# A change to a kernel

A Trainium2 kernel in raw Bass. Each change is traced through the code before it is run; then its result is given, and at the end why.

## The inputs

From the reference program:

~~~python
D_MODEL = 1024
BATCH = 1
SEQ = 1024
DEPTH = 1
DEC_BATCH = 1
DEC_SEQ = 64
PAST_LEN = 128
CHUNK = 64
HEAD_DIM = 64
MIX_WIDTH = D_MODEL
W_A = MIX_WIDTH // 2
W_B = MIX_WIDTH - W_A
H_A = W_A // HEAD_DIM
H_B = W_B // HEAD_DIM
N_PREV_CHUNKS = 8
BAND_CHUNKS = N_PREV_CHUNKS + 1
BAND_PAST = N_PREV_CHUNKS * CHUNK
REL_CLIP = 128
N_REL = 2 * REL_CLIP + 1
Q_BLOCK = 128
N_GROUPS = 4
EXPERTS_PER_GROUP = 8
N_EXPERTS = N_GROUPS * EXPERTS_PER_GROUP
TOP_K_IN_GROUP = 2
D_EXPERT = D_MODEL // 4
IN_COLS = 3 * W_A + H_A + 3 * W_B
SPLITS = (W_A, 2 * W_A, 3 * W_A, 3 * W_A + H_A, 3 * W_A + H_A + W_B, 3 * W_A + H_A + 2 * W_B)
N_MOD = 6
RMS_EPS = 1e-6
ATTN_SCALE = HEAD_DIM ** -0.5
FORGET_BIAS_INIT = 3.0
kernel_name = 'hymba_fox_chunkband_hmoe_stream_step'
~~~

## The kernel

This version passes the check below. Parts that the changes do not touch are left out, as marked.

~~~python
from contextlib import ExitStack
import concourse.bass as bass
from concourse import mybir
F32 = mybir.dt.float32
F32R = mybir.dt.float32r
I32 = mybir.dt.int32
ALU = mybir.AluOpType
ACT = mybir.ActivationFunctionType
AX = mybir.AxisListType
P = 128
D = 1024
NC = D // P
SEQ, DEC, PAST = 1024, 64, 128
NT = SEQ // P
TOK = SEQ + DEC
HD = 64
PAIRS = 4
UNITS = 2 * (NT + 1)
KEYS = SEQ + PAST + DEC
BAND_TILES = 5
BAND = BAND_TILES * P
# ... lines 22 to 47 stand in the diff
HELD = 4
def rows_of(t):
    return DEC if isinstance(t, int) and t == NT else P
def cond_of(t):
    return 1 if isinstance(t, int) and t == NT else 0
def alone(eng, sem, value, waited):
    eng.wait_ge(sem, value)
    eng.sem_inc(waited, 1)
def ahead(i, j, m):
    return (j + m) % 2, i + (j + m) // 2
def rep(ap, dim, n):
    a = ap.unsqueeze(dim)
    shape = list(a.shape)
    shape[dim] = n
    return a.to_broadcast(shape)
class Scope:
# ... lines 64 to 66 left out
    def sb(self, name, shape, dt=F32):
        return self.ctx.enter_context(self.nc.sbuf_tensor(f"{self.name}_{name}_sb", shape, dt))
    def ps(self, name, shape, dt=F32):
        return self.ctx.enter_context(self.nc.psum_tensor(f"{self.name}_{name}_ps", shape, dt))
    def sem(self, name):
        self.sems.append(self.ctx.enter_context(self.nc.semaphore(f"{self.name}_{name}_sem")))
        return self.sems[-1]
class Own:
    def __init__(self, eng, sem, base=0):
        self.eng, self.sem, self.base, self.n = eng, sem, base, 0
    def __call__(self, ins, wait=True):
        ins.then_inc(self.sem, 1)
        self.n += 1
        if wait:
            self.eng.wait_ge(self.sem, self.base + self.n)
def build(nc, a, o):
    with ExitStack() as ctx:
        keep = Scope(nc, ctx, "keep")
        consts = keep.sb("consts", [P, K_END])
# ... lines 86 to 96 stand in the diff
            yrows=nc.dram_tensor("expert_rows", (2 * TOK, D), F32, kind="Internal").ap(),
        )
        with ExitStack() as attention:
            hT = [attention.enter_context(nc.sbuf_tensor(f"hT_{n}", [P, NC, TOK], F32R)) for n in ("hi", "lo")]
# ... lines 101 to 107 left out
            k["w_ld"], k["w_split"] = w_scope.sem("ld"), w_scope.sem("split")
            for group in ("fox", "band"):
                with ExitStack() as c:
# ... lines 111 to 116 stand in the diff
                experts(nc, Scope(nc, c2, "moe"), a, k)
            with ExitStack() as c2:
                finish(nc, Scope(nc, c2, "fin"), a, o, k, g2)
def modulation_rows(pe, w, sc, out):
    parts = P // GROUP
    for kc in range(NC):
        first = GROUP * (kc % parts)
        ins = pe.matmul(out[first:first + GROUP, :], sc[:, kc, :], w[:, kc, :], start=(kc < parts), stop=(kc >= NC - parts))
    return ins
def modulate_in(nc, s, a, o, k, hT):
    consts, vecs, mod = k["consts"], k["vecs"], k["mod"]
# ... lines 128 to 149 left out
    mod_ps = s.ps("mod", [P, 512])
    f_ps = s.ps("f", [P, 3 * 512])
    mod_rows = [s.sb(f"mod_rows{j}", [P, 512]) for j in range(2)]
    vec_ld, c_ld, wf_ld = s.sem("vec_ld"), s.sem("c_ld"), s.sem("wf_ld")
# ... lines 154 to 159 left out
    xT_ready, xT_out_act, xT_out_dve = s.sem("xT_ready"), s.sem("xT_out_act"), s.sem("xT_out_dve")
# ... lines 161 to 165 left out
    xp, xs = a["x_prompt"][0], a["x_sample"][0]
    block = s.ctx.enter_context(nc.Block())
# ... lines 168 to 174 stand in the diff
            load_half(n)
        sp.dma_start(w_f[:, :, :], a["w_f"]).then_inc(wf_ld, 16)
# ... lines 177 to 215 left out
        def load(t, j):
            r = rows_of(t)
            src = xs if r == DEC else xp[bass.ds(t * P, P), :]
            act.dma_start(x[j][0:r, :], src).then_inc(x_ld[j], 16)
        for t in range(2):
            load(t, t)
        own = Own(act, own_act)
# ... lines 223 to 262 left out
        ident = consts[:, K_ID:K_ID + P]
# ... lines 264 to 315 left out
        own = Own(dve, own_dve)
# ... lines 317 to 358 left out
        one = consts[0:8, K_ONES:K_ONES + 1]
# ... lines 360 to 369 left out
    first = max(0, t - BAND_TILES + 1) if group == "band" else 0
    return [(b * P, P, b) for b in range(first, t + 1)]
def attend(nc, s, group, a, o, k, hT, w):
    fox = group == "fox"
    consts, rows_all, waited = k["consts"], k["rows_all"], k["waited"]
    g = 0 if fox else 1
    ident = consts[:, K_ID:K_ID + P]
    h_hi, h_lo = hT
    most = SEQ if fox else BAND
    kv = s.sb("kv", [P, NT + 1, 2, P])
    cache = s.sb("cache", [P, 2, P])
    twice = s.sb("twice", [P, 2, 2, 2, HD])
    q_both = s.sb("q_both", [P, 2, TOK], F32R)
# ... lines 383 to 389 stand in the diff
    rden = s.sb("rden", [P, UNITS])
    if fox:
        bias = s.sb("forget", [P, 2, KEYS])
        ident_r = s.sb("ident_r", [P, P], F32R)
        causal_r = s.sb("causal_r", [P, P], F32R)
# ... lines 395 to 397 left out
    pT_ps = s.ps("pT", [P, NT, P])
    o_ps = [s.ps(f"o{j}", [P, 512]) for j in range(2)]
    banks = [s_ps[n // 2][:, 512 * (n % 2):512 * (n % 2) + 512] for n in range(4)]
    slot = [t % 4 for t in range(NT)] + [1]
    w_ld, w_split = k["w_ld"], k["w_split"]
    cache_ld, bias_ld = s.sem("cache_ld"), s.sem("bias_ld")
    bias_set = None if fox else s.sem("bias_set")
    rows_ready, kv_out, q_twice, k_twice = s.sem("rows_ready"), s.sem("kv_out"), s.sem("q_twice"), s.sem("k_twice")
    T_ready, hi_done, lo_done = s.sem("T_ready"), s.sem("hi_done"), s.sem("lo_done")
    s_ready, max_done, exp_done = s.sem("s_ready"), s.sem("max_done"), s.sem("exp_done")
# ... lines 408 to 413 stand in the diff
    units = [(ORDER[u // 2], u % 2) for u in range(UNITS)]
    keys = [unit_keys(group, t) for t, _ in units]
    chunks = [[(b, min(b + 4, len(kb))) for b in range(0, len(kb), 4)] for kb in keys]
    chunk0 = [sum(len(c) for c in chunks[:u]) for u in range(UNITS + 1)]
    @block.sync
    def _(sp):
# ... lines 420 to 425 left out
        def store_rows(i):
            t0 = 0 if fox else NT - o["k_b_prompt"].shape[0] // P
            for n, name in enumerate(("k", "v")):
                dst = o[f"{name}_{'a' if fox else 'b'}_prompt"][:, bass.ds(i * P, P)]
                sp.dma_start(dst.rearrange("(t p) n -> p t n", p=P), kv[:, t0:NT, n, :]).then_inc(stored, 16)
                dst = o[f"{name}_{'a' if fox else 'b'}_sample"][:, bass.ds(i * P, P)]
                sp.dma_start(dst, kv[0:DEC, NT, n, :]).then_inc(stored, 16)
        if fox:
            load_w(0)
# ... lines 435 to 442 stand in the diff
                sp.dma_start(cache[:, n, :], a[f"cache_{name}_{'a' if fox else 'b'}"][:, bass.ds(i * P, P)])\
                  .then_inc(cache_ld, 16)
            sp.wait_ge(kv_out, TILES * (i + 1))
# ... lines 446 to 486 left out
    def _(pe):
        with pe.Fori(0, PAIRS) as i:
# ... lines 489 to 535 left out
            def transpose(u):
                (t, h), kb = units[u], keys[u]
                r = rows_of(t)
                alone(pe, exp_done, UNITS * i + u + 1, waited)
                for b0, b1 in chunks[u]:
                    for b in range(b0, b1):
# ... lines 542 to 559 stand in the diff
                r = rows_of(ORDER[at])
                alone(pe, oT_out, TILES * i + at + 1, waited)
                pe.transpose(o_ps[at % 2][0:r, P:2 * P], oT[:, 0:r], ident).then_inc(back_ready, 1)
# ... lines 563 to 573 left out
            for u in range(UNITS):
                if u:
                    alone(pe, pT_out, chunk0[UNITS] * i + chunk0[u], waited)
# ... lines 577 to 587 stand in the diff
        if fox:
            for m in range(2):
                kc = slice(4 * m, 4 * m + 4)
                dve.wait_ge(w_split, 2 * m + 1)
                dve.tensor_tensor(w["lo"][:, kc, :], w["raw"][:, :, :], w["hi"][:, kc, :], ALU.subtract).then_inc(w_split, 1)
        with dve.Fori(0, PAIRS) as i:
# ... lines 594 to 608 left out
            def row_max(u):
                (t, h), kb = units[u], keys[u]
                r, n = rows_of(t), sum(b[1] for b in kb)
                alone(dve, s_ready, UNITS * i + u + 1, waited)
                j0 = kb[0][0] if fox else ((BAND_TILES - 1) * P - PAST if t == NT else BAND - n)
                dve.tensor_tensor_reduce(probs[u % 2][0:r, 0:n], s_ps[u % 2][0:r, 0:n], bias[0:r, h, j0:j0 + n],
                                         -SCALE, BIG, ALU.add, ALU.min, nmax[0:r, u:u + 1]).then_inc(max_done, 1)
# ... lines 616 to 630 stand in the diff
            if not fox:
                dve.tensor_scalar(bias[:, :, :], bias[:, :, :], 1.0 / SCALE, None, ALU.mult).then_inc(bias_set, 1)
                alone(dve, bias_set, i + 1, waited)
                dve.memset(bias[P // 2:P, :, 0:HD], NEG)
                dve.memset(bias[0:P // 2, :, BAND - HD:BAND], NEG).then_inc(masks_set, 1)
# ... lines 636 to 652 left out
    def _(act):
        if fox:
            for m in range(2):
# ... lines 656 to 662 stand in the diff
                act.wait_ge(kv_out, TILES * i + t + 1)
                act.wait_ge(T_ready, TS * i + t)
# ... lines 665 to 667 left out
            def upper(t):
# ... lines 669 to 674 left out
                act.activation(k_hi[:, :, k0:k0 + r], bank[:, 2:4, :], ACT.Copy).then_inc(hi_done, 1)
            def exp(u):
                r, n = rows_of(units[u][0]), sum(b[1] for b in keys[u])
                act.wait_ge(max_done, UNITS * i + u + 1)
                act.activation(probs[u % 2][0:r, 0:n], probs[u % 2][0:r, 0:n], ACT.Exp, bias=nmax[0:r, u:u + 1],
# ... lines 680 to 686 stand in the diff
                r = rows_of(t)
                act.wait_ge(back_ready, TILES * i + at + 1)
                act.wait_ge(rden_done, UNITS * i + 2 * at + 2)
                for h in range(2):
                    ins = act.activation(rows_all[0:r, t, bass.ds(i * P + (512 * g + HD * h), HD)],
                                         o_ps[at % 2][0:r, P + HD * h:P + HD * h + HD], ACT.Copy,
                                         scale=rden[0:r, 2 * at + h:2 * at + h + 1])
# ... lines 694 to 711 left out
def mix_out(nc, s, a, o, k, g2):
    consts, vecs, mod, rows_all, table = k["consts"], k["vecs"], k["mod"], k["rows_all"], k["table"]
    waited = k["waited"]
    ident = consts[:, K_ID:K_ID + P]
    ones = consts[:, K_ONES:K_ONES + P]
# ... lines 717 to 722 stand in the diff
    x = s.sb("x", [P, D])
    osq = s.sb("osq", [P, D])
    hs, hr = s.sb("head_ms", [P, 16]), s.sb("head_rstd", [P, 16])
    on = s.sb("on", [P, D])
# ... lines 727 to 730 left out
    h2 = s.sb("h2", [P, D])
# ... lines 732 to 747 left out
    picked = s.sb("picked", [P, NE])
    before = s.sb("before", [P, NE])
    slot = s.sb("slot", [P, NE])
    junk = s.sb("junk", [P, NE])
    slot_f = s.sb("slot_f", [P, 2])
# ... lines 753 to 765 stand in the diff
    ld, gate_cols, gate_ready, gate_out = s.sem("ld"), s.sem("gate_cols"), s.sem("gate_ready"), s.sem("gate_out")
    half_set, scaled, zeroed = s.sem("half_set"), s.sem("scaled"), s.sem("zeroed")
    osq_done, hms_done, hr_done, on_ready = s.sem("osq_done"), s.sem("hms_done"), s.sem("hr_done"), s.sem("on_ready")
    oT_ready, oT_out, y_ready, y_used = s.sem("oT_ready"), s.sem("oT_out"), s.sem("y_ready"), s.sem("y_used")
    x_ld, x1_done, xsq_done, ms_done, rstd_done = (s.sem(n) for n in ("x_ld", "x1_done", "xsq_done", "ms_done", "rstd_done"))
    scaled_h2, h2_ready, h2_stored = s.sem("scaled_h2"), s.sem("h2_ready"), s.sem("h2_stored")
# ... lines 772 to 777 stand in the diff
    GATES = [(G1, g1), (SH2, sh2), (SC2, a2), (G2, g2)]
    LOOP = range(0, NT - 3)
    def over_steps(eng, step):
# ... lines 781 to 788 left out
    def tile_rows(t, r):
        return rows_all[0:r, bass.ds(t, 1), :].rearrange("p a n -> p (a n)")
    @block.sync
    def _(sp):
# ... lines 793 to 798 stand in the diff
                r = rows_of(t)
                sp.wait_ge(x1_done, t)
                sp.dma_start(x[0:r, :], xs if r == DEC else xp[bass.ds(t * P, P), :]).then_inc(x_ld, 16)
# ... lines 802 to 839 left out
    def _(pe):
        pe.wait_ge(gate_cols, 1)
        for n, (sec, _) in enumerate(GATES):
            for cond in range(2):
                m = 2 * n + cond
                dst = (oT_ps, h2T_ps)[m % 2]
                if m >= 2:
                    pe.wait_ge(gate_out, m - 1)
                for c in range(NC):
                    col = a2col[:, c, cond:cond + 1] if sec == SC2 else mod[:, sec, c, cond:cond + 1]
                    ins = pe.matmul(dst[:, c, :], col.to_broadcast([P, P]), ident, start=True, stop=True)
# ... lines 851 to 857 stand in the diff
            for c in range(NC):
                ins = pe.transpose(oT_ps[:, c, 0:r], on[0:r, c * P:(c + 1) * P], ident[0:r, 0:r])
# ... lines 860 to 881 left out
            ins.then_inc(lg_ready, 1)
        def positions(t):
# ... lines 884 to 890 stand in the diff
                transpose_h(n)
# ... lines 892 to 898 left out
                positions(n)
# ... lines 900 to 905 stand in the diff
            _, dst = GATES[m // 2]
            src = (oT_ps, h2T_ps)[m % 2]
            act.wait_ge(gate_ready, m + 1)
            act.activation(dst[:, m % 2, :], src[:, :, :].rearrange("p c n -> p (c n)"), ACT.Copy).then_inc(gate_out, 1)
# ... lines 910 to 934 left out
    @block.vector
# ... lines 936 to 942 stand in the diff
        dve.tensor_copy(tok[:, :, :], consts[:, K_TOK:K_TOK + 4].rearrange("p (a b) -> p a b", a=2)).then_inc(w_own, 1)
# ... lines 944 to 1024 left out
        def step(n):
# ... lines 1026 to 1033 left out
                normalise_o(n + 3)
            if live(n):
# ... lines 1036 to 1068 stand in the diff
    hidden = s.sb("hidden", [P, DE])
    hT = s.sb("hT", [P, 2, P])
    y = [s.sb(f"y{j}", [P, D]) for j in range(2)]
    xT_ps = s.ps("xT", [P, NC, P])
# ... lines 1073 to 1246 stand in the diff
    ya = s.sb("ya", [P, NT + 1, D])
    yb = [s.sb(f"yb{j}", [P, D]) for j in range(2)]
# ... lines 1249 to 1256 left out
        s.sem(n) for n in ("summed", "gated", "x_done", "sq_done", "ms_done", "rstd_done", "out_ready"))
# ... lines 1258 to 1274 left out
        def load(t, j):
            r = rows_of(t)
            sp.dma_start(tile_rows(ya, t), k["yrows"][bass.ds(t * P, r), :]).then_inc(y_ld[j], 16)
            sp.dma_start(yb[j][0:r, :], k["yrows"][bass.ds(t * P + TOK, r), :]).then_inc(y_ld[j], 16)
# ... lines 1279 to 1313 left out
    def _(dve):
# ... lines 1315 to 1321 left out
        def normalise(t, j, nth):
            r = rows_of(t)
            dve.wait_ge(sq_done, t + 1)
            dve.tensor_scalar(ms[0:r, j:j + 1], ms[0:r, j:j + 1], 1.0 / D, EPS, ALU.mult, ALU.add).then_inc(ms_done, 1)
            dve.wait_ge(rstd_done, t + 1)
            dve.scalar_tensor_tensor(tile_rows(ya, t), tile_rows(ya, t), rstd[0:r, j:j + 1], norm[0:r, :],
                                     ALU.mult, ALU.mult).then_inc(out_ready, 1)
# ... lines 1329 to 1335 stand in the diff
    c[:, K_BEFORE:K_BEFORE + P] = i < j
    c[:, K_ONES:K_ONES + P] = 1.0
# ... lines 1338 to 1345 stand in the diff
def kernel(**inputs):
    import numpy as np
# ... lines 1348 to 1359 left out
    vecs = np.concatenate([
        rows(c2).reshape(P, 16), by_partition(x["b_ada"][0]), by_partition(x["norm_mix"][0]),
        by_partition(np.concatenate([x["onorm_a"][0], x["onorm_b"][0]])), by_partition(x["norm_ffn"][0])], 1)
# ... lines 1363 to 1402 left out
~~~

## The check

Each version is built for the chip and then run in the instruction-level simulator with its race detector on. The run must end, and the outputs must be finite and agree with the reference within bounds. A version can fail by a data race, a semaphore race, a deadlock, NaN or inf, wrong values, a read of memory that it has not written, or a refusal by the build. The simulator fills memory that was never written with NaN and refuses most reads of bytes that still belong to an earlier tile.

## Change 1, to the kernel above

~~~diff
--- before.py
+++ after.py
@@ -22,26 +22,31 @@
 NG, EPG, NE = 4, 8, 32
 NR = NG + NE
 DE = 256
-NBLK = (2 * TOK + NE * (P - 1)) // P
-REGION = 9 * P
+BLOCK = 64
+NBLK = (2 * TOK + NE * (BLOCK - 1)) // BLOCK
+ROUNDS = (NBLK + 3) // 4
+QUADS = (ROUNDS + 1) // 2
+REGION = TOK
 DUMMY = NE * REGION
 LISTS = DUMMY + P
-TABLE = NBLK + 4
+SLOTS = 3
+T_START, T_EXPERT, T_SLOT, T_NEED, T_HELD, T_FREE, T_ROUNDS, T_LOADS = 0, 2 * P, 3 * P, 4 * P, 5 * P, 6 * P, 7 * P, 7 * P + 1
+TABLE = 7 * P + 2
 SCALE = HD ** -0.5
 EPS = 1e-6
 NEG = -1e30 / SCALE
 FAR = 1 << 20
 BIG = 1e38
 V_C, V_BADA, V_NMIX, V_ONORM, V_NFFN, V_END = 0, 16, 64, 72, 80, 88
-K_ID, K_CAUSAL, K_BEFORE, K_ONES = 0, P, 2 * P, 3 * P
-K_PRIG = 4 * P
+K_ID, K_ONES = 0, P
+K_PRIG = 2 * P
 K_PRIE = K_PRIG + NG
 K_BASE = K_PRIE + NE
-K_THR = K_BASE + NE
-K_BLK = K_THR + 9
-K_TOK = K_BLK + TABLE
+K_TOK = K_BASE + NE
 K_SUM = K_TOK + 4
 K_END = K_SUM + 2
+K_CAUSAL, K_BEFORE = K_END, K_END + P
+K_ALL = K_END + 2 * P
 SH1, SC1, G1, SH2, SC2, G2 = range(6)
 HALVES = 12
 GROUP = 32
@@ -86,11 +91,10 @@
         vecs = keep.sb("vecs", [P, V_END])
         mod = keep.sb("mod", [P, 6, NC, 2])
         rows_all = keep.sb("rows_all", [P, NT + 1, D])
-        table = keep.sb("table", [1, 2 + 2 * TABLE], I32)
         waited = keep.sem("waited")
         k = dict(
             waited=waited,
-            consts=consts, vecs=vecs, mod=mod, rows_all=rows_all, table=table,
+            consts=consts, vecs=vecs, mod=mod, rows_all=rows_all,
             forget=nc.dram_tensor("forget_bias", (8, KEYS), F32, kind="Internal").ap(),
             h2=nc.dram_tensor("h2_rows", (TOK, D), F32, kind="Internal").ap(),
             lists=nc.dram_tensor("lists", (LISTS, 4), I32, kind="Internal").ap(),
@@ -111,6 +115,7 @@
                     attend(nc, Scope(nc, c, group), group, a, o, k, hT, w)
         with ExitStack() as c:
             g2 = c.enter_context(nc.sbuf_tensor("gate2_rows", [P, 2, D], F32))
+            k["table"] = c.enter_context(nc.sbuf_tensor("block_table", [1, TABLE], I32))
             with ExitStack() as c2:
                 mix_out(nc, Scope(nc, c2, "mix"), a, o, k, g2)
             with ExitStack() as c2:
@@ -168,7 +173,7 @@
     @block.sync
     def _(sp):
         sp.dma_start(vecs[:, :], a["vecs"]).then_inc(vec_ld, 16)
-        sp.dma_start(consts[:, :], a["consts"]).then_inc(c_ld, 16)
+        sp.dma_start(consts[:, :], a["consts"][:, 0:K_END]).then_inc(c_ld, 16)
         def load_half(n):
             sp.dma_start(w_ada[n % HELD][:, :, :], a["w_ada"][n]).then_inc(w_ld[n % HELD], 16)
         for n in range(HELD):
@@ -383,7 +388,7 @@
     k_hi = s.sb("k_hi", [P, 2, KEYS], F32R)
     k_lo = s.sb("k_lo", [P, 2, KEYS], F32R)
     probs = [s.sb(f"probs{j}", [P, most]) for j in range(2)]
-    pT = [s.sb(f"pT{j}", [P, most // P, P]) for j in range(2)]
+    pT = [s.sb(f"pT{j}", [P, most // P, P]) for j in range(3)]
     oT = s.sb("oT", [P, P])
     nmax = s.sb("nmax", [P, UNITS])
     denom = s.sb("denom", [P, UNITS])
@@ -408,6 +413,7 @@
     pT_ready, pT_out, o_ready, oT_out, back_ready, rden_done, o_out = (
         s.sem(n) for n in ("pT_ready", "pT_out", "o_ready", "oT_out", "back_ready", "rden_done", "o_out"))
     stored, masks_set = s.sem("stored"), s.sem("masks_set")
+    causal_ld = s.sem("causal_ld") if fox else None
     block = s.ctx.enter_context(nc.Block())
     TILES, TS = NT + 1, NT + 2
     ORDER = [0, 4, 1, 5, 2, 6, 3, 7, NT]
@@ -435,8 +441,8 @@
             for sem in k["past"]:
                 sp.sem_clear(sem)
         with sp.Fori(0, PAIRS) as i:
-            sp.wait_ge(o_ready, UNITS * i)
-            sp.wait_ge(max_done, UNITS * i)
+            alone(sp, o_ready, TILES * i, waited)
+            alone(sp, max_done, UNITS * i, waited)
             src = k["forget"][bass.ds(2 * i, 2), :] if fox else None
             sp.dma_start(bias[:, :, :], rep(src, 0, P) if fox else a["rel"][:, bass.ds(2 * i, 2), :]).then_inc(bias_ld, 16)
             for n, name in enumerate(("k", "v")):
@@ -542,18 +548,18 @@
                         m = kb[b][1]
                         ins = pe.transpose(pT_ps[0:m, b, 0:r], probs[u % 2][0:r, b * P:b * P + m], ident[0:r, 0:r])
                     ins.then_inc(pT_ready, 1)
-            def values(u):
-                (t, h), kb = units[u], keys[u]
+            def values(at):
+                u = 2 * at
+                kb = keys[u]
+                t = ORDER[at]
                 r = rows_of(t)
-                at = u // 2
-                if at >= 2 and h == 0:
+                if at >= 2:
                     alone(pe, o_out, TILES * i + at - 1, waited)
-                for n, (b0, b1) in enumerate(chunks[u]):
-                    alone(pe, pT_out, chunk0[UNITS] * i + chunk0[u] + n + 1, waited)
-                    for b in range(b0, b1):
-                        _, m, vt = kb[b]
+                alone(pe, pT_out, chunk0[UNITS] * i + chunk0[u + 2], waited)
+                for b, (_, m, vt) in enumerate(kb):
+                    for h in range(2):
                         v = cache[0:m, 1, HD * h:HD * h + HD] if vt == "cache" else kv[0:m, vt, 1, HD * h:HD * h + HD]
-                        ins = pe.matmul(o_ps[at % 2][HD * h:HD * h + HD, 0:r], v, pT[u % 2][0:m, b, 0:r],
+                        ins = pe.matmul(o_ps[at % 2][HD * h:HD * h + HD, 0:r], v, pT[(u + h) % 3][0:m, b, 0:r],
                                         start=(b == 0), stop=(b == len(kb) - 1))
                 ins.then_inc(o_ready, 1)
             def to_rows(at):
@@ -577,11 +583,11 @@
                 transpose(u)
                 if u + 2 < UNITS:
                     scores(u + 2)
-                if u:
-                    values(u - 1)
+                if u % 2 == 0 and u >= 2:
+                    values(u // 2 - 1)
                 if u % 2 == 1 and u >= 3:
                     to_rows(u // 2 - 1)
-            values(UNITS - 1)
+            values(TILES - 1)
             to_rows(TILES - 1)
     @block.vector
     def _(dve):
@@ -616,15 +622,15 @@
             def move_pT(u):
                 (t, h), kb = units[u], keys[u]
                 r = rows_of(t)
-                if u >= 2:
-                    alone(dve, o_ready, UNITS * i + u - 1, waited)
+                if u >= 3:
+                    alone(dve, o_ready, TILES * i + (u - 3) // 2 + 1, waited)
                 for n, (b0, b1) in enumerate(chunks[u]):
                     dve.wait_ge(pT_ready, chunk0[UNITS] * i + chunk0[u] + n + 1)
                     if t == NT:
-                        dve.tensor_copy(pT[u % 2][:, 0, 0:r], pT_ps[:, 0, 0:r])
-                        ins = dve.tensor_copy(pT[u % 2][0:DEC, 1, 0:r], pT_ps[0:DEC, 1, 0:r])
+                        dve.tensor_copy(pT[u % 3][:, 0, 0:r], pT_ps[:, 0, 0:r])
+                        ins = dve.tensor_copy(pT[u % 3][0:DEC, 1, 0:r], pT_ps[0:DEC, 1, 0:r])
                     else:
-                        ins = dve.tensor_copy(pT[u % 2][:, b0:b1, :], pT_ps[:, b0:b1, :])
+                        ins = dve.tensor_copy(pT[u % 3][:, b0:b1, :], pT_ps[:, b0:b1, :])
                     ins.then_inc(pT_out, 1)
                 dve.reciprocal(rden[0:r, u:u + 1], denom[0:r, u:u + 1]).then_inc(rden_done, 1)
             alone(dve, bias_ld, 16 * (i + 1), waited)
@@ -656,7 +662,9 @@
                 act.wait_ge(w_ld, 16 * (m + 1))
                 act.activation(w["hi"][:, 4 * m:4 * m + 4, :], w["raw"][:, :, :], ACT.Copy).then_inc(w_split, 1)
             act.activation(ident_r[:, :], ident, ACT.Copy).then_inc(masks_set, 1)
-            act.activation(causal_r[:, :], consts[:, K_CAUSAL:K_CAUSAL + P], ACT.Copy).then_inc(masks_set, 1)
+            act.dma_start(probs[0][:, 0:P], a["consts"][:, K_CAUSAL:K_CAUSAL + P]).then_inc(causal_ld, 16)
+            act.wait_ge(causal_ld, 16)
+            act.activation(causal_r[:, :], probs[0][:, 0:P], ACT.Copy).then_inc(masks_set, 1)
         with act.Fori(0, PAIRS) as i:
             def q_rows(t):
                 r = rows_of(t)
@@ -680,7 +688,7 @@
                                scale=-1.0, accum_out=denom[0:r, u:u + 1]).then_inc(exp_done, 1)
             def columns_out(at):
                 r = rows_of(ORDER[at])
-                act.wait_ge(o_ready, UNITS * i + 2 * at + 2)
+                act.wait_ge(o_ready, TILES * i + at + 1)
                 act.activation(oT[:, 0:r], o_ps[at % 2][:, 0:r], ACT.Copy).then_inc(oT_out, 1)
             def rows_out(at):
                 t = ORDER[at]
@@ -717,6 +725,7 @@
     w_out = s.sb("w_out", [P, NC, D])
     w_r = s.sb("w_r", [P, NC, NR])
     b_r = s.sb("b_r", [P, NR])
+    earlier = s.sb("earlier", [P, P])
     g1, sh2, a2 = (s.sb(n, [P, 2, D]) for n in ("gate1_rows", "shift2_rows", "scale2_rows"))
     a2col = s.sb("a2col", [P, NC, 2])
     half = s.sb("minus_half", [P, 2 * NG * 2])
@@ -753,13 +762,12 @@
     slot_i = s.sb("slot_i", [P, 2], I32)
     tok = s.sb("tok", [P, 2, 2])
     entry = s.sb("entry", [P, 2, 4], I32)
-    cnt = s.sb("cnt", [1, NE])
-    need = s.sb("need", [1, NE, 9])
-    nb, cb = s.sb("nb", [1, NE]), s.sb("cb", [1, NE])
-    done = s.sb("done", [1, TABLE, NE])
-    eb, bb, start = s.sb("eb", [1, TABLE]), s.sb("bb", [1, TABLE]), s.sb("start", [1, TABLE])
-    pairs = s.sb("pairs", [1, NBLK // 2])
-    steps = s.sb("steps", [1, 1])
+    nb_i, half_i, rounds_i = s.sb("nb_i", [P, NE], I32), s.sb("half_i", [P, 1], I32), s.sb("rounds_i", [P, 1], I32)
+    nb = s.sb("nb", [P, 2, NE])
+    first, some, ended, rank = (s.sb(n, [P, 2 * NE]) for n in ("first", "some", "ended", "rank"))
+    done, spare = s.sb("done", [P, 2 * NE]), s.sb("spare", [P, 2 * NE])
+    steps, beyond, at, passed, over, place = (s.sb(n, [P, 1]) for n in ("steps", "beyond", "at", "passed", "over", "place"))
+    cols = s.sb("cols", [P, 9])
     oT_ps, h2T_ps = s.ps("oT", [P, NC, P]), s.ps("h2T", [P, NC, P])
     y_ps = s.ps("y", [P, D])
     lg_ps, pos_ps = s.ps("lg", [P, 512]), s.ps("pos", [P, 512])
@@ -772,6 +780,7 @@
     h2T_ready, h2T_out, lg_ready, lg_used = s.sem("h2T_ready"), s.sem("h2T_out"), s.sem("lg_ready"), s.sem("lg_used")
     dg_done, eg_done, dv_done, ev_done = s.sem("dg_done"), s.sem("eg_done"), s.sem("dv_done"), s.sem("ev_done")
     picked_done, pos_ready, slots_done, listed = (s.sem(n) for n in ("picked_done", "pos_ready", "slots_done", "listed"))
+    cols_done, table_ready = s.sem("cols_done"), s.sem("table_ready")
     cnt_ready, own_dve, w_own, g_own = s.sem("cnt_ready"), s.sem("own_dve"), s.sem("w_own"), s.sem("g_own")
     xp, xs = a["x_prompt"][0], a["x_sample"][0]
     block = s.ctx.enter_context(nc.Block())
@@ -793,6 +802,7 @@
         sp.dma_start(w_out[:, :, :], a["w_out"]).then_inc(ld, 16)
         sp.dma_start(w_r[:, :, :], a["w_r"]).then_inc(ld, 16)
         sp.dma_start(b_r[:, :], rep(a["b_r"], 0, P)).then_inc(ld, 16)
+        sp.dma_start(earlier[:, :], a["consts"][:, K_BEFORE:K_BEFORE + P]).then_inc(ld, 16)
         def step(n):
             t = n + 1
             if live(t):
@@ -851,7 +861,7 @@
                 ins.then_inc(gate_ready, 1)
         pe.wait_ge(gate_out, 2 * len(GATES))
         pe.wait_ge(scaled, NC)
-        pe.wait_ge(ld, 48)
+        pe.wait_ge(ld, 64)
         def transpose_o(t):
             r = rows_of(t)
             pe.wait_ge(on_ready, t + 1)
@@ -884,7 +894,7 @@
             r = rows_of(t)
             pe.wait_ge(picked_done, t + 1)
             pe.wait_ge(slots_done, t)
-            pe.matmul(pos_ps[0:r, 0:NE], consts[0:r, K_BEFORE:K_BEFORE + r], picked[0:r, :], start=True, stop=False)
+            pe.matmul(pos_ps[0:r, 0:NE], earlier[0:r, 0:r], picked[0:r, :], start=True, stop=False)
             pe.matmul(pos_ps[0:r, 0:NE], ones[:, 0:r], before[:, :], start=False, stop=True).then_inc(pos_ready, 1)
         def step(n):
             if live(n):
@@ -900,6 +910,12 @@
         over_steps(pe, step)
         pe.wait_ge(slots_done, NT + 1)
         pe.matmul(pos_ps[:, 64:64 + NE], ones, before[:, :], start=True, stop=True).then_inc(cnt_ready, 1)
+        pe.wait_ge(cols_done, 1)
+        for n in range(7):
+            pe.matmul(y_ps[0:1, n * P:(n + 1) * P], cols[:, n:n + 1], ident, start=True, stop=True)
+        for n in range(2):
+            ins = pe.matmul(y_ps[0:1, 7 * P + n:7 * P + n + 1], cols[:, 7 + n:8 + n], ident[:, 0:1], start=True, stop=True)
+        ins.then_inc(table_ready, 1)
     @block.scalar
     def _(act):
         for m in range(2 * len(GATES)):
@@ -936,7 +952,7 @@
     def _(dve):
         dve.scalar_tensor_tensor(a2col[:, :, :], mod[:, SC2, :, :], 1.0, rep(vecs[:, V_NFFN:V_NFFN + 8], 2, 2),
                                  ALU.add, ALU.mult).then_inc(gate_cols, 1)
-        dve.wait_ge(ld, 48)
+        dve.wait_ge(ld, 64)
         for c in range(NC):
             dve.tensor_scalar(w_out[:, c, :], w_out[:, c, :], vecs[:, V_ONORM + c:V_ONORM + c + 1], None, ALU.mult)\
                .then_inc(scaled, 1)
@@ -1036,33 +1052,70 @@
                 pick(n)
         over_steps(dve, step)
         dve.wait_ge(slots_done, NT + 1)
+        index = consts[:, K_TOK:K_TOK + 1]
         own = Own(dve, g_own)
         dve.wait_ge(cnt_ready, 1)
-        own(dve.tensor_copy(cnt[:, :], pos_ps[0:1, 64:64 + NE]))
-        own(dve.tensor_tensor(need[:, :, :], rep(cnt[:, :], 2, 9), rep(consts[0:1, K_THR:K_THR + 9], 1, NE), ALU.is_gt))
-        own(dve.tensor_reduce(nb[:, :], need[:, :, :], AX.X, ALU.add))
-        own(dve.tensor_tensor_scan(cb[:, :], ones[0:1, 0:NE], nb[:, :], 0.0, ALU.mult, ALU.add))
-        blk = consts[0:1, K_BLK:K_BLK + TABLE]
-        own(dve.tensor_tensor(done[:, :, :], rep(cb[:, :], 1, TABLE), rep(blk, 2, NE), ALU.is_le))
-        own(dve.tensor_reduce(eb[:, :], done[:, :, :], AX.X, ALU.add))
-        own(dve.tensor_tensor(done[:, :, :], done[:, :, :], rep(nb[:, :], 1, TABLE), ALU.mult))
-        own(dve.tensor_reduce(bb[:, :], done[:, :, :], AX.X, ALU.add))
-        own(dve.tensor_tensor(bb[:, :], blk, bb[:, :], ALU.subtract))
-        own(dve.tensor_scalar(bb[:, :], bb[:, :], float(P), None, ALU.mult))
-        own(dve.scalar_tensor_tensor(start[:, :], eb[:, :], float(REGION), bb[:, :], ALU.mult, ALU.add))
-        own(dve.tensor_scalar(table[:, 2 + TABLE:2 + 2 * TABLE], start[:, :], float(DUMMY), None, ALU.min))
-        own(dve.tensor_scalar(table[:, 2:2 + TABLE], eb[:, :], float(NE - 1), None, ALU.min))
-        even = consts[0:1, K_BLK:K_BLK + NBLK].rearrange("p (n two) -> p n two", two=2)[:, :, 0]
-        own(dve.tensor_scalar(pairs[:, :], even, cb[:, NE - 1:NE], None, ALU.is_lt))
-        own(dve.tensor_reduce(steps[:, :], pairs[:, :], AX.X, ALU.add))
-        own(dve.tensor_copy(table[:, 0:1], steps[:, :]))
+        cnt = pos_ps[:, 64:64 + NE]
+        one = ones[:, 0:2 * NE]
+        own(dve.tensor_scalar(nb_i[:, :], cnt, float(BLOCK - 1), None, ALU.add))
+        own(dve.tensor_scalar(nb_i[:, :], nb_i[:, :], 6, None, ALU.logical_shift_right))
+        own(dve.tensor_copy(nb[:, 1, :], nb_i[:, :]))
+        own(dve.scalar_tensor_tensor(nb[:, 0, :], nb[:, 1, :], 1.0, nb[:, 1, :], ALU.is_gt, ALU.mult))
+        own(dve.tensor_tensor(nb[:, 1, :], nb[:, 1, :], nb[:, 0, :], ALU.subtract))
+        blocks = nb[:, :, :].rearrange("p a n -> p (a n)")
+        own(dve.tensor_scalar(some[:, :], blocks, 0.0, None, ALU.is_gt))
+        own(dve.tensor_tensor_scan(ended[:, :], one, blocks, 0.0, ALU.mult, ALU.add))
+        own(dve.tensor_tensor_scan(rank[:, :], one, some[:, :], 0.0, ALU.mult, ALU.add))
+        own(dve.tensor_tensor(first[:, :], ended[:, :], blocks, ALU.subtract))
+        total = ended[:, 2 * NE - 1:2 * NE]
+        own(dve.tensor_scalar(half_i[:, :], total, 1.0, None, ALU.add))
+        own(dve.tensor_scalar(half_i[:, :], half_i[:, :], 1, None, ALU.logical_shift_right))
+        own(dve.tensor_copy(steps[:, :], half_i[:, :]))
+        own(dve.tensor_scalar(rounds_i[:, :], steps[:, :], 1.0, None, ALU.add))
+        own(dve.tensor_scalar(rounds_i[:, :], rounds_i[:, :], 1, None, ALU.logical_shift_right))
+        own(dve.tensor_copy(cols[:, 7:8], rounds_i[:, :]))
+        own(dve.scalar_tensor_tensor(spare[:, :], first[:, :], steps[:, 0:1], some[:, :], ALU.is_lt, ALU.mult))
+        own(dve.tensor_reduce(cols[:, 8:9], spare[:, :], AX.X, ALU.add))
+        own(dve.tensor_scalar(beyond[:, :], index, steps[:, 0:1], float(P), ALU.is_ge, ALU.mult))
+        for lane in range(2):
+            own(dve.tensor_tensor(place[:, :], index, (beyond, steps)[lane][:, :], ALU.add))
+            own(dve.tensor_scalar(done[:, :], ended[:, :], place[:, 0:1], None, ALU.is_le))
+            own(dve.tensor_reduce(at[:, :], done[:, :], AX.X, ALU.add))
+            own(dve.tensor_tensor_reduce(spare[:, :], done[:, :], blocks, 1.0, 0.0, ALU.mult, ALU.add, passed[:, :]))
+            own(dve.tensor_tensor(passed[:, :], place[:, :], passed[:, :], ALU.subtract))
+            own(dve.tensor_scalar(passed[:, :], passed[:, :], float(BLOCK), None, ALU.mult))
+            own(dve.tensor_scalar(over[:, :], at[:, :], float(NE), -float(NE), ALU.is_ge, ALU.mult))
+            own(dve.tensor_tensor(at[:, :], at[:, :], over[:, :], ALU.add))
+            own(dve.scalar_tensor_tensor(passed[:, :], at[:, :], float(REGION), passed[:, :], ALU.mult, ALU.add))
+            own(dve.tensor_scalar(cols[:, lane:lane + 1], passed[:, :], float(DUMMY), None, ALU.min))
+            if lane == 1:
+                own(dve.tensor_scalar(cols[:, 2:3], at[:, :], float(NE - 1), None, ALU.min))
+            else:
+                own(dve.tensor_tensor_reduce(spare[:, :], done[:, :], some[:, :], 1.0, 0.0, ALU.mult, ALU.add, place[:, :]))
+                own(dve.tensor_scalar(place[:, :], place[:, :], 1.0, None, ALU.add))
+                own(dve.tensor_tensor(cols[:, 4:5], place[:, :], cols[:, 8:9], ALU.min))
+                own(dve.tensor_scalar(place[:, :], cols[:, 4:5], -1.0, None, ALU.add))
+                own(dve.tensor_scalar(half_i[:, :], place[:, :], 86.0, None, ALU.mult))
+                own(dve.tensor_scalar(half_i[:, :], half_i[:, :], 8, None, ALU.logical_shift_right))
+                own(dve.tensor_copy(over[:, :], half_i[:, :]))
+                own(dve.scalar_tensor_tensor(cols[:, 3:4], over[:, :], -float(SLOTS), place[:, :], ALU.mult, ALU.add))
+        own(dve.tensor_scalar(done[:, :], rank[:, :], index, None, ALU.is_le))
+        own(dve.tensor_reduce(at[:, :], done[:, :], AX.X, ALU.add))
+        own(dve.tensor_scalar(over[:, :], at[:, :], float(NE), -float(NE), ALU.is_ge, ALU.mult))
+        own(dve.tensor_tensor(at[:, :], at[:, :], over[:, :], ALU.add))
+        own(dve.tensor_scalar(cols[:, 5:6], at[:, :], float(NE - 1), None, ALU.min))
+        own(dve.tensor_scalar(done[:, :], rank[:, :], -1.0, index, ALU.add, ALU.is_le))
+        own(dve.tensor_tensor_reduce(spare[:, :], done[:, :], blocks, 1.0, 0.0, ALU.mult, ALU.add, passed[:, :]))
+        dve.tensor_tensor(cols[:, 6:7], passed[:, :], steps[:, :], ALU.min).then_inc(cols_done, 1)
+        dve.wait_ge(table_ready, 1)
+        own(dve.tensor_copy(table[:, :], y_ps[0:1, 0:TABLE]))
 def experts(nc, s, a, k):
     consts, table, waited = k["consts"], k["table"], k["waited"]
     ident = consts[:, K_ID:K_ID + P]
-    w_gu = [s.sb(f"w_gu{j}", [P, NC, 2 * DE]) for j in range(2)]
-    w_dn = [s.sb(f"w_dn{j}", [P, 2, D]) for j in range(2)]
-    g_list = [s.sb(f"gather_list{j}", [P, 4], I32) for j in range(2)]
-    s_list = [s.sb(f"scatter_list{j}", [P, 4], I32) for j in range(2)]
+    a_gu, a_dn = s.sb("a_gu", [P, SLOTS, NC, 2 * DE]), s.sb("a_dn", [P, SLOTS, 2, D])
+    b_gu = [s.sb(f"b_gu{j}", [P, NC, 2 * DE]) for j in range(2)]
+    b_dn = [s.sb(f"b_dn{j}", [P, 2, D]) for j in range(2)]
+    entry = [s.sb(f"entries{r}", [P, 4], I32) for r in range(4)]
     x = [s.sb(f"x{j}", [P, D]) for j in range(2)]
     xT = s.sb("xT", [P, NC, P])
     gate = s.sb("gate", [P, DE])
@@ -1073,174 +1126,190 @@
     gu_ps = [s.ps(f"gu{j}", [P, 512]) for j in range(2)]
     hT_ps = s.ps("hT", [P, 512])
     y_ps = s.ps("y", [P, D])
-    gu_ld, dn_ld, gl_ld, sl_ld, gathered, scattered = (
-        [s.sem(f"{n}{j}") for j in range(2)] for n in ("gu_ld", "dn_ld", "gl_ld", "sl_ld", "gathered", "scattered"))
+    listed, gathered, scattered, gu_ld, dn_ld = (
+        [s.sem(f"{n}{j}") for j in range(2)] for n in ("listed", "gathered", "scattered", "gu_ld", "dn_ld"))
+    slot_ld = [s.sem(f"slot_ld{n}") for n in range(SLOTS)]
+    loaded = s.sem("loaded")
     cleared, xT_ready, xT_out_act, xT_out_dve = (s.sem(n) for n in ("cleared", "xT_ready", "xT_out_act", "xT_out_dve"))
     gu_ready, gate_done, hidden_done, hT_ready, hT_out = (
         s.sem(n) for n in ("gu_ready", "gate_done", "hidden_done", "hT_ready", "hT_out"))
     y_ready, y_out_act, y_out_dve = s.sem("y_ready"), s.sem("y_out_act"), s.sem("y_out_dve")
     block = s.ctx.enter_context(nc.Block())
+    LANE = [slice(BLOCK * m, BLOCK * m + BLOCK) for m in range(2)]
+    def look(eng, first, n, low, high):
+        return eng.value_load(table[0:1, bass.ds(n + first, 1)], min_val=low, max_val=high)
     def steps(eng, body):
-        n = eng.value_load(table[0:1, 0:1], min_val=1, max_val=NBLK // 2)
-        with eng.Fori(0, NBLK // 2) as i:
-            with eng.If(i < n):
-                for j in range(2):
-                    body(i, j)
-            with eng.Else():
-                eng.nop()
+        n = look(eng, T_ROUNDS, 0, 1, ROUNDS)
+        with eng.Fori(0, QUADS) as i:
+            for h in range(2):
+                with eng.If(2 * i + h < n):
+                    for j in range(2):
+                        body(4 * i + (2 * h + j), 2 * i + h, j, 2 * h + j, n)
+                with eng.Else():
+                    eng.nop()
         return n
+    def weights(eng, ex, gu, dn, gu_sem, dn_sem):
+        if gu is not None:
+            eng.dma_start(gu, a["w_gu"][bass.ds(ex, 1)].rearrange("a p k n -> p (a k) n")).then_inc(gu_sem, 16)
+        if dn is not None:
+            eng.dma_start(dn, a["w_dn"][bass.ds(ex, 1)].rearrange("a p k n -> p (a k) n")).then_inc(dn_sem, 16)
     @block.sync
     def _(sp):
-        def expert(b):
-            return sp.value_load(table[0:1, bass.ds(b + 2, 1)], min_val=0, max_val=NE - 1)
-        def start(b):
-            return sp.value_load(table[0:1, bass.ds(b + (2 + TABLE), 1)], min_val=0, max_val=DUMMY)
-        def gate_up(ex, j):
-            sp.dma_start(w_gu[j][:, :, :], a["w_gu"][bass.ds(ex, 1)].rearrange("a p k n -> p (a k) n")).then_inc(gu_ld[j], 16)
-        def down(ex, j):
-            sp.dma_start(w_dn[j][:, :, :], a["w_dn"][bass.ds(ex, 1)].rearrange("a p k n -> p (a k) n")).then_inc(dn_ld[j], 16)
-        def entries(first, dst, sem):
-            sp.dma_start(dst[:, :], k["lists"][bass.ds(first, P), :]).then_inc(sem, 16)
-        for j in range(2):
-            entries(start(j), g_list[j], gl_ld[j])
-            gate_up(expert(j), j)
-        for j in range(2):
-            first = start(2 + j)
-            sp.wait_ge(gathered[j], 16)
-            entries(first, g_list[j], gl_ld[j])
-        down(expert(0), 0)
-        entries(start(0), s_list[0], sl_ld[0])
-        def body(i, j):
-            b = 2 * i + j
-            e2, e1, s4, s1 = expert(b + 2), expert(b + 1), start(b + 4), start(b + 1)
-            alone(sp, gu_ready, b + 1, waited)
-            gate_up(e2, j)
-            alone(sp, y_ready, b, waited)
-            down(e1, 1 - j)
-            q, n = ahead(i, j, 2)
-            alone(sp, gathered[q], 16 * (n + 1), waited)
-            entries(s4, g_list[j], gl_ld[j])
-            alone(sp, scattered[1 - j], 16 * (i + j), waited)
-            entries(s1, s_list[1 - j], sl_ld[1 - j])
-        n = steps(sp, body)
-        alone(sp, gu_ld[0], 16 * n + 16, waited)
-        alone(sp, gu_ld[1], 16 * n + 16, waited)
-        alone(sp, dn_ld[0], 16 * n + 16, waited)
-        alone(sp, dn_ld[1], 16 * n, waited)
-        alone(sp, gl_ld[0], 16 * n + 32, waited)
-        alone(sp, gl_ld[1], 16 * n + 32, waited)
-        alone(sp, sl_ld[0], 16 * n + 16, waited)
-        alone(sp, sl_ld[1], 16 * n, waited)
+        def load(m):
+            r = m % SLOTS
+            weights(sp, look(sp, T_HELD, m, 0, NE - 1), a_gu[:, r, :, :], a_dn[:, r, :, :], slot_ld[r], slot_ld[r])
+        def landed(m):
+            sp.wait_ge(slot_ld[m % SLOTS], 32 * (m // SLOTS + 1))
+            sp.sem_inc(loaded, 1)
+        loads = look(sp, T_LOADS, 0, 1, NE)
+        def where(m, body):
+            with sp.If(loads > m):
+                body(m)
+            with sp.Else():
+                sp.nop()
+        def follow(m):
+            last = look(sp, T_FREE, m - SLOTS, 1, 2 * ROUNDS)
+            alone(sp, y_ready, last, waited)
+            load(m)
+        load(0)
+        for m in range(1, SLOTS):
+            where(m, load)
+        landed(0)
+        for m in range(NE - 1):
+            where(m + 1, landed)
+            if m + SLOTS < NE:
+                where(m + SLOTS, follow)
     @block.gpsimd
     def _(pool):
         for j in range(2):
             pool.memset(x[j][:, :], 0.0).then_inc(cleared, 1)
         pool.wait_ge(cleared, 2)
-        def gather(j, nth):
-            alone(pool, gl_ld[j], 16 * (nth + 1), waited)
-            pool.indirect_dma_start(x[j][:, :], None, k["h2"], bass.IndirectOffsetOnAxis(ap=g_list[j][:, 0:1], axis=0),
+        def gather(j, nth, r):
+            alone(pool, listed[j], 32 * (nth + 1), waited)
+            pool.indirect_dma_start(x[j][:, :], None, k["h2"], bass.IndirectOffsetOnAxis(ap=entry[r][:, 0:1], axis=0),
                                     bounds_check=TOK - 1, oob_is_err=False).then_inc(gathered[j], 16)
-        gather(0, 0)
-        gather(1, 0)
-        pool.wait_ge(xT_ready, 1)
-        gather(0, 1)
-        def body(i, j):
-            b = 2 * i + j
-            pool.wait_ge(xT_ready, b + 2)
-            gather(*ahead(i, j, 3))
-            pool.wait_ge(sl_ld[j], 16 * (i + 1))
-            pool.wait_ge(y_out_act, b + 1)
-            alone(pool, y_out_dve, b + 1, waited)
-            pool.indirect_dma_start(k["yrows"], bass.IndirectOffsetOnAxis(ap=s_list[j][:, 1:2], axis=0), y[j][:, :], None,
+        gather(0, 0, 0)
+        gather(1, 0, 1)
+        def body(p, u, j, r, n):
+            pool.wait_ge(xT_ready, p + 1)
+            gather(j, u + 1, (r + 2) % 4)
+            pool.wait_ge(y_out_act, p + 1)
+            alone(pool, y_out_dve, p + 1, waited)
+            pool.indirect_dma_start(k["yrows"], bass.IndirectOffsetOnAxis(ap=entry[r][:, 1:2], axis=0), y[j][:, :], None,
                                     bounds_check=2 * TOK - 1, oob_is_err=False).then_inc(scattered[j], 16)
         n = steps(pool, body)
-        alone(pool, scattered[0], 16 * n, waited)
-        alone(pool, scattered[1], 16 * n, waited)
-        alone(pool, gathered[0], 16 * n + 32, waited)
-        alone(pool, gathered[1], 16 * n + 16, waited)
+        for j in range(2):
+            alone(pool, scattered[j], 16 * n, waited)
+            alone(pool, gathered[j], 16 * n + 16, waited)
     @block.tensor
     def _(pe):
-        def transpose_x(j, nth):
-            pe.wait_ge(gathered[j], 16 * (nth + 1))
+        def transpose_x(j, u):
+            pe.wait_ge(gathered[j], 16 * (u + 1))
             for c in range(NC):
                 ins = pe.transpose(xT_ps[:, c, :], x[j][:, c * P:(c + 1) * P], ident)
             ins.then_inc(xT_ready, 1)
-        def gate_up(j, nth):
-            b = 2 * nth + j
-            pe.wait_ge(gu_ld[j], 16 * (nth + 1))
-            pe.wait_ge(xT_out_act, b + 1)
-            pe.wait_ge(xT_out_dve, b + 1)
+        def gate_up(p, u, j):
+            slot = look(pe, T_SLOT, p, 0, SLOTS - 1)
+            need = look(pe, T_NEED, p, 1, NE)
+            alone(pe, loaded, need, waited)
+            alone(pe, gu_ld[j], 16 * (u + 1), waited)
+            alone(pe, xT_out_act, p + 1, waited)
+            pe.wait_ge(xT_out_dve, p + 1)
             for c in range(NC):
-                ins = pe.matmul(gu_ps[j][:, :], xT[:, c, :], w_gu[j][:, c, :], start=(c == 0), stop=(c == NC - 1))
+                pe.matmul(gu_ps[j][LANE[0], :], xT[:, c, LANE[0]],
+                          a_gu[:, bass.ds(slot, 1), c, :].rearrange("p a n -> p (a n)"),
+                          start=(c == 0), stop=(c == NC - 1))
+                ins = pe.matmul(gu_ps[j][LANE[1], :], xT[:, c, LANE[1]], b_gu[j][:, c, :],
+                                start=(c == 0), stop=(c == NC - 1))
             ins.then_inc(gu_ready, 1)
-        def transpose_hidden(b):
-            pe.wait_ge(hidden_done, b + 1)
+        def transpose_hidden(p):
+            pe.wait_ge(hidden_done, p + 1)
             for c in range(2):
                 ins = pe.transpose(hT_ps[:, c * P:(c + 1) * P], hidden[:, c * P:(c + 1) * P], ident)
             ins.then_inc(hT_ready, 1)
-        def down(j, nth):
-            b = 2 * nth + j
-            pe.wait_ge(dn_ld[j], 16 * (nth + 1))
-            pe.wait_ge(hT_out, b + 1)
-            pe.wait_ge(y_out_act, b)
-            pe.wait_ge(y_out_dve, b)
+        def down(p, u, j):
+            slot = look(pe, T_SLOT, p, 0, SLOTS - 1)
+            alone(pe, dn_ld[j], 16 * (u + 1), waited)
+            alone(pe, hT_out, p + 1, waited)
+            alone(pe, y_out_act, p, waited)
+            pe.wait_ge(y_out_dve, p)
             for n in range(2):
+                cols = slice(512 * n, 512 * n + 512)
                 for c in range(2):
-                    ins = pe.matmul(y_ps[:, 512 * n:512 * n + 512], hT[:, c, :], w_dn[j][:, c, 512 * n:512 * n + 512],
+                    pe.matmul(y_ps[LANE[0], cols], hT[:, c, LANE[0]],
+                              a_dn[:, bass.ds(slot, 1), c, cols].rearrange("p a n -> p (a n)"),
+                              start=(c == 0), stop=(c == 1))
+                    ins = pe.matmul(y_ps[LANE[1], cols], hT[:, c, LANE[1]], b_dn[j][:, c, cols],
                                     start=(c == 0), stop=(c == 1))
             ins.then_inc(y_ready, 1)
         transpose_x(0, 0)
-        gate_up(0, 0)
+        gate_up(0, 0, 0)
         transpose_x(1, 0)
-        def body(i, j):
-            gate_up(*ahead(i, j, 1))
-            transpose_hidden(2 * i + j)
-            transpose_x(*ahead(i, j, 2))
-            down(j, i)
+        def body(p, u, j, r, n):
+            gate_up(p + 1, u + j, 1 - j)
+            transpose_hidden(p)
+            transpose_x(j, u + 1)
+            down(p, u, j)
         steps(pe, body)
     @block.scalar
     def _(act):
-        def move_xT(b):
-            act.wait_ge(xT_ready, b + 1)
+        def lists(p, r, sem):
+            for m in range(2):
+                start = look(act, T_START + P * m, p, 0, DUMMY)
+                act.dma_start(entry[r][LANE[m], :], k["lists"][bass.ds(start, BLOCK), :]).then_inc(sem, 16)
+        def expert(p):
+            return look(act, T_EXPERT, p, 0, NE - 1)
+        def move_xT(p):
+            act.wait_ge(xT_ready, p + 1)
             act.activation(xT[:, 0:4, :], xT_ps[:, 0:4, :], ACT.Copy).then_inc(xT_out_act, 1)
-        def silu(b, j):
-            act.wait_ge(gu_ready, b + 1)
-            act.wait_ge(hidden_done, b)
+        def silu(p, j):
+            act.wait_ge(gu_ready, p + 1)
+            act.wait_ge(hidden_done, p)
             act.activation(gate[:, :], gu_ps[j][:, 0:DE], ACT.Silu).then_inc(gate_done, 1)
+        for p in range(2):
+            lists(p, p, listed[p])
+            weights(act, expert(p), b_gu[p][:, :, :], b_dn[p][:, :, :], gu_ld[p], dn_ld[p])
         move_xT(0)
+        lists(2, 2, listed[0])
         silu(0, 0)
         move_xT(1)
-        def body(i, j):
-            b = 2 * i + j
-            move_xT(b + 2)
-            act.wait_ge(y_ready, b + 1)
-            act.wait_ge(sl_ld[j], 16 * (i + 1))
-            act.activation(y[j][:, 0:512], y_ps[:, 0:512], ACT.Copy, scale=s_list[j][:, 2:3].bitcast(F32))\
-               .then_inc(y_out_act, 1)
-            silu(b + 1, 1 - j)
-        steps(act, body)
+        def body(p, u, j, r, n):
+            with act.If(u + 1 < n):
+                weights(act, expert(p + 2), b_gu[j][:, :, :], None, gu_ld[j], None)
+            with act.Else():
+                act.sem_inc(gu_ld[j], 16)
+            move_xT(p + 2)
+            act.wait_ge(y_ready, p + 1)
+            act.activation(y[j][:, 0:512], y_ps[:, 0:512], ACT.Copy, scale=entry[r][:, 2:3].bitcast(F32))               .then_inc(y_out_act, 1)
+            with act.If(u + 1 < n):
+                weights(act, expert(p + 2), None, b_dn[j][:, :, :], None, dn_ld[j])
+            with act.Else():
+                act.nop()
+            silu(p + 1, 1 - j)
+            alone(act, scattered[1 - j], 16 * (u + j), waited)
+            lists(p + 3, (r + 3) % 4, listed[1 - j])
+        n = steps(act, body)
+        alone(act, listed[0], 32 * n + 64, waited)
+        alone(act, listed[1], 32 * n + 32, waited)
     @block.vector
     def _(dve):
-        def move_xT(b):
-            dve.wait_ge(xT_ready, b + 1)
+        def move_xT(p):
+            dve.wait_ge(xT_ready, p + 1)
             dve.tensor_copy(xT[:, 4:8, :], xT_ps[:, 4:8, :]).then_inc(xT_out_dve, 1)
-        def gate_times_up(b, j):
-            dve.wait_ge(gate_done, b + 1)
-            dve.wait_ge(hT_ready, b)
+        def gate_times_up(p, j):
+            dve.wait_ge(gate_done, p + 1)
+            dve.wait_ge(hT_ready, p)
             dve.tensor_tensor(hidden[:, :], gate[:, :], gu_ps[j][:, DE:2 * DE], ALU.mult).then_inc(hidden_done, 1)
         move_xT(0)
         gate_times_up(0, 0)
         move_xT(1)
-        def body(i, j):
-            b = 2 * i + j
-            dve.wait_ge(hT_ready, b + 1)
+        def body(p, u, j, r, n):
+            dve.wait_ge(hT_ready, p + 1)
             dve.tensor_copy(hT[:, :, :], hT_ps[:, 0:2 * P].rearrange("p (c n) -> p c n", c=2)).then_inc(hT_out, 1)
-            move_xT(b + 2)
-            dve.wait_ge(y_ready, b + 1)
-            dve.wait_ge(sl_ld[j], 16 * (i + 1))
-            dve.tensor_scalar(y[j][:, 512:1024], y_ps[:, 512:1024], s_list[j][:, 2:3].bitcast(F32), None, ALU.mult)\
-               .then_inc(y_out_dve, 1)
-            gate_times_up(b + 1, 1 - j)
+            move_xT(p + 2)
+            dve.wait_ge(y_ready, p + 1)
+            dve.tensor_scalar(y[j][:, 512:1024], y_ps[:, 512:1024], entry[r][:, 2:3].bitcast(F32), None, ALU.mult)               .then_inc(y_out_dve, 1)
+            gate_times_up(p + 1, 1 - j)
         steps(dve, body)
 def finish(nc, s, a, o, k, g2):
     rows_all = k["rows_all"]
@@ -1329,7 +1398,7 @@
         in_turn(dve, residual, normalise)
 def constants():
     import numpy as np
-    c = np.zeros((P, K_END), np.float32)
+    c = np.zeros((P, K_ALL), np.float32)
     i, j = np.arange(P)[:, None], np.arange(P)[None, :]
     c[:, K_ID:K_ID + P] = i == j
     c[:, K_CAUSAL:K_CAUSAL + P] = np.where(j <= i, 0.0, NEG)
@@ -1338,8 +1407,6 @@
     c[:, K_PRIG:K_PRIG + NG] = NG - np.arange(NG)
     c[:, K_PRIE:K_PRIE + NE] = NE - np.arange(NE)
     c[:, K_BASE:K_BASE + NE] = REGION * np.arange(NE)
-    c[:, K_THR:K_THR + 9] = P * np.arange(9)
-    c[:, K_BLK:K_BLK + TABLE] = np.arange(TABLE)
     c[:, K_TOK:K_TOK + 4] = np.arange(P)[:, None] + np.array([0, 0, 0, TOK])
     c[:, K_SUM:K_SUM + 2] = i % GROUP == np.arange(2)
     return c
~~~

### Trace

1. Hunks in order.
   - Constants: BLOCK=64, NBLK, ROUNDS, QUADS, REGION=TOK, table offsets. K_CAUSAL and K_BEFORE move past K_END. `table` moves into a later scope.
   - Modulation: loads only `consts[:, 0:K_END]`.
   - Attention: `pT` has three buffers, `o_ready` counts tiles, and the causal mask comes by DMA through `probs[0]`.
   - mix_out: `earlier` load (`ld` 48 to 64), per-partition table maths in `cols`, nine matmuls into `y_ps`, `table_ready`.
   - experts: two 64-row lanes, three resident slots for lane 0, double buffers for lane 1, four `entry` tiles.
   - constants(): width K_ALL.

2. Sizes. NBLK=(2176+2016)//64=65, ROUNDS=17, QUADS=9, REGION=1088=17·64, DUMMY=34816, LISTS=34944=273·128. The largest real start is 31·1088+16·64=34752, and its 64 rows end at 34816. DUMMY+64 is inside LISTS. TABLE=898.

3. Does the SBUF hold it? In fox, `pT` grows by 4096 B. `consts` loses 317 floats (1268 B) and `table` leaves (424 B). The printed fox tensors, with keep, give:
   - hT 69632, rows_all 36864, kv 9216, cache 1024, twice 2048, q_both 8704
   - k_hi, k_lo and forget 29184, probs 8192, pT 12288, oT 512, masks 1024
   - small ones 216, mod 384, vecs 352, consts 1320

   That is 180960 B. The allocation of `w` is left out. Hi and lo of [8,384] plus a half-size raw would be 30720, giving 211680 against about 212,800. This fits, but rests on an unseen size. Experts: 73728+49152+8192+4096+3072+8192+64=146496; with rows_all, keep, g2 and table, 197200. Fits. PSUM in experts is 2+2+1+2=7 banks.

4. `pT` reuse. Unit u overwrites unit u-3. `move_pT(3)` waits for `o_ready` 1, from values(0), which PE issues at u=2 needing only units 0 and 1. `move_pT(5)` waits for 2; values(1) is issued at u=4 and needs units 2 and 3. `move_pT(17)` waits for 8; values(7) comes at u=16. There is no cycle. On the next pair, u=0,1,2 overwrite units 15,16,17 with no `o_ready` wait. Is that a race? Each waits for `pT_ready` from a transpose that PE issues after values(8), and the Trainium skill states that matmuls complete in program order. Closed.

5. The o banks. `values(at)` alternates h, so two open groups share a bank. They write partitions 0-63 and 64-127. The skill's PSUM page makes `first_mm` clear only the quadrants written, so neither clears the other. The wait `o_out` ≥ TILES·i+at-1 still covers tile at-2. `columns_out` waits for at+1, which arrives at the old place, u=2at+2.

6. Causal mask. ACT loads `probs[0][:, 0:P]`, waits for 16, copies it, and increments `masks_set`. The PE wait on `masks_set` before scores is left out; the first later writer of `probs[0]`, row_max(0), waits for `s_ready` of scores that use the mask. Nothing printed breaks this.

7. Table maths. `nb[:,0]` holds counts above one block, `nb[:,1]` the single-block experts, so at most 32 of 64 segments are nonempty. `ended` and `rank` are inclusive sums. With total=65: steps=33, rounds=17. Lane 0, p=0: `done` is empty, need=1, slot 0. For p≥33, `beyond`=128, place exceeds total, at=64 becomes 32, and the start is at least 34816, clipped to DUMMY. Need is clipped to `loads`. Lane 1 starts at p+33; p=32 gives place 65=total, a dummy, expert clipped to 31. The modulo: place·86>>8 for 31 is 2666>>8=10, so 31-30=1, correct; 29 gives 2494>>8=9, correct.

8. T_HELD at m counts rank≤m, giving segment m. T_FREE sums blocks with rank-1≤m, the end of segment m, clipped to steps. All nine columns of `cols` are written on 128 partitions before `cols_done`. `y_ps` columns 0..897 are all written by start=True matmuls, since 7·128+2=898. Repeated starts clear bits but not data. The values are integers below 2^24. Shifts act on int32 tiles, and each dependent DVE step waits through `Own`. PSUM is the only-input `cnt` in one op.

9. Does SP deadlock or overwrite a slot early? Order: landed 0, landed 1, follow 3, landed 2, follow 4. follow(m+3) waits for `y_ready`≥end(m), and landed(m+2) comes behind it. PE needs m+2 first at p≥end(m)+1. Before gate_up(p), down(p-2) has run, so `y_ready` reaches p-1≥end(m). No cycle. That same wait means every read of slot m%3 is finished. landed(m) has passed before slot_ld[m%3] is reused, so no wait can be met by mixed increments.

10. Lists. Prologue: positions 0 and 1, then 2 after move_xT(0). Its `xT_ready` wait proves that Pool passed `listed[0]`≥32. Body p issues position p+3 into the tile of p-1 after `scattered[1-j]`≥16(u+j): p=2 (u=1, j=0) needs scattered[1]=16, position 1; p=3 needs scattered[0]=32, position 2. Scatter follows both y writers, so all readers of that entry are done. Totals: listed[0]=64+32n and listed[1]=32+32n, matching the final waits.

11. DVE lost its `sl_ld` wait. Can it write `y[j]` under scatter p-2? DVE waits for `xT_ready`≥p+3 in move_xT(p+2). That needs gather p+2, whose list ACT issued in body p-1 after waiting for scatter p-2. Closed. ACT makes that wait itself. The same chain makes `entry[r]` visible to DVE.

12. Lane 1 weights. ACT reloads b_gu[j] in body p after silu(p) saw `gu_ready` p+1, and b_dn[j] after `y_ready` p+1. On the last round the Else adds 16 to `gu_ld[j]`, so gate_up(2n), waiting for 16(n+1), is met; PE's earlier wait was already passed. down's last wait is 16n = 16+16(n-1). gate_up(2n) reads old but initialised weights and the last held slot.

13. Operands. The lane matmuls write 64 rows at partition 0 or 64, N=512, one bank, with groups in separate quadrants. Table indices reach p+3=38 inside 128-wide sections. Value ranges hold: rounds≤17, free≤33, need 1..32. x is zeroed before gathers. SP makes about sixty `value_load` calls; nothing printed gives a register limit.

14. Weighing. No printed line gives a fault. The riskiest new access is DVE's write of `y[j]` without a list wait, closed by `alone(act, scattered[1 - j], 16 * (u + j), waited)` before `lists(p + 3, ...)`. The remainder of doubt is fox space, register use and unseen lines. The forecast is that the version passes.

Verdict before the run: it passes the check (chance of passing: 77 in 100).

### Result

The version passed the check. It also gave the right result on a Trainium2 chip.

## Why change 1 passed

A near version failed with a semaphore race:

~~~text
SemaphoreRace: Pool (I-6858) waits for semaphore $226 moe_listed0_sem >= 32, which can be met by Activation (I-7821) (incremented it to 16), Activation (I-7835) (incremented it to 32) and also by Activation (I-7915) (incremented it to 48), Activation (I-7929) (incremented it to 64): on hardware the wait may pass after either.
~~~

From that version to this one:

~~~diff
--- before.py
+++ after.py
@@ -1267,9 +1267,9 @@
             act.wait_ge(hidden_done, p)
             act.activation(gate[:, :], gu_ps[j][:, 0:DE], ACT.Silu).then_inc(gate_done, 1)
-        for p in range(3):
-            lists(p, p, listed[p % 2])
-            if p < 2:
-                weights(act, expert(p), b_gu[p][:, :, :], b_dn[p][:, :, :], gu_ld[p], dn_ld[p])
+        for p in range(2):
+            lists(p, p, listed[p])
+            weights(act, expert(p), b_gu[p][:, :, :], b_dn[p][:, :, :], gu_ld[p], dn_ld[p])
         move_xT(0)
+        lists(2, 2, listed[0])
         silu(0, 0)
         move_xT(1)
~~~

The easiest break was in the `listed` semaphores. Each position issues two 64-row list DMAs, each adding 16, and Pool's first gather waits for `listed[0]` to reach 32. In the near version `for p in range(3)` with `listed[p % 2]` issued positions 0 and 2 on `listed[0]` with no wait between. The message names the four increments, to 16, 32, 48 and 64, and says the wait for 32 may pass after either pair. The skill's DMA page gives the same rule: two DMAs in flight that share one semaphore can fill each other's count, so a gather could start before its own list had landed.

Here `lists(2, 2, listed[0])` follows `move_xT(0)`. That call waits for `xT_ready` 1, incremented by the last transpose of `transpose_x(0, 0)`, which waits for `gathered[0]` 16. That count comes from the first gather, which Pool issues only after `alone(pool, listed[j], 32 * (nth + 1), waited)` passed at 32. So the DMAs of position 2 start after that wait.

In the loop, `move_xT(p + 2)` keeps the order. Its gather for position p+2 stands behind Pool's wait for position p+1, which uses the same semaphore as `lists(p + 3, ...)`.

The trace in hindsight. The forecast was right. Step 10 decided it: "Its `xT_ready` wait proves that Pool passed `listed[0]`≥32" is exactly the order that the near version lacked.

Step 13 is false in "Table indices reach p+3=38". With at most 17 rounds the guard stops at p=33, so the reached index is 36; 38 belongs to the guarded-off p=35. Step 7 is too strong in "`done` is empty": leading segments with no blocks have `ended` = 0 and are counted in `done` at place 0. The product with `some` drops them, so need=1 and slot 0 still hold.

Step 3 rested on the unseen size of `w`, and step 6 on a PE mask wait that is left out. The pass settles that the build found space and accepted the `value_load` calls, and that the simulator saw no race on `probs[0]`. The chip run gave the right result.

To carry over. When a prologue issues list DMAs several positions ahead on alternating semaphores, find the wait that proves, before the next DMA on that semaphore is issued, that the consumer passed the earlier position's count or that the increments it counts have all arrived.
